# A change to a kernel

A Trainium2 kernel in Tile. Each change is traced through the code before it is run; then its result is given, and at the end why.

## The inputs

From the reference program:

~~~python
D_MODEL = 2048
BATCH = 1
SEQ = 512
DEPTH = 1
HEAD_DIM = 64
A_HEADS = 8
A_WIDTH = A_HEADS * HEAD_DIM
DILATED_PAIRS = ((128, 1), (512, 4), (2048, 16))
B_WIDTH = 512
CONV_WIDTH = 31
C_Q_HEADS = 16
C_KV_HEADS = 2
C_WIDTH = C_Q_HEADS * HEAD_DIM
C_WINDOW = 128
MIX_WIDTH = A_WIDTH + B_WIDTH + C_WIDTH
IN_WIDTHS = (A_WIDTH, A_WIDTH, A_WIDTH,
             B_WIDTH, B_WIDTH,
             C_WIDTH, C_KV_HEADS * HEAD_DIM, C_KV_HEADS * HEAD_DIM)
IN_WIDTH = sum(IN_WIDTHS)
D_FF = -(-(8 * D_MODEL) // (3 * 256)) * 256
BLOCK = 128
EPS = 1e-6
kernel_name = "hybrid_dilated_conformer_swa_sink_block"
_drawn_inputs = setup_inputs
def setup_inputs(seed: int = 0) -> dict:
    key = jax.random.key(seed)
    ks = jax.random.split(key, 17)
    f32 = jnp.float32
    nrm = lambda k, shp: jax.random.normal(k, shp, dtype=f32)
    return {
        "x": nrm(ks[0], (BATCH, SEQ, D_MODEL)),
        "norm1_g": 1.0 + 0.02 * nrm(ks[1], (DEPTH, D_MODEL)),
        "w_in": nrm(ks[2], (DEPTH, D_MODEL, IN_WIDTH)) * D_MODEL ** -0.5,
        "a_q_g": 1.0 + 0.02 * nrm(ks[3], (DEPTH, HEAD_DIM)),
        "a_k_g": 1.0 + 0.02 * nrm(ks[4], (DEPTH, HEAD_DIM)),
        "conv_w": nrm(ks[5], (DEPTH, CONV_WIDTH, B_WIDTH)) * CONV_WIDTH ** -0.5,
        "conv_b": 0.02 * nrm(ks[6], (DEPTH, B_WIDTH)),
        "conv_ln_g": 1.0 + 0.02 * nrm(ks[7], (DEPTH, B_WIDTH)),
        "conv_ln_b": 0.02 * nrm(ks[8], (DEPTH, B_WIDTH)),
        "c_q_g": 1.0 + 0.02 * nrm(ks[9], (DEPTH, HEAD_DIM)),
        "c_k_g": 1.0 + 0.02 * nrm(ks[10], (DEPTH, HEAD_DIM)),
        "c_sinks": 0.5 * nrm(ks[11], (DEPTH, C_Q_HEADS)),
        "w_out": nrm(ks[12], (DEPTH, MIX_WIDTH, D_MODEL)) * MIX_WIDTH ** -0.5,
        "norm2_g": 1.0 + 0.02 * nrm(ks[13], (DEPTH, D_MODEL)),
        "w_gate": nrm(ks[14], (DEPTH, D_MODEL, D_FF)) * D_MODEL ** -0.5,
        "w_up": nrm(ks[15], (DEPTH, D_MODEL, D_FF)) * D_MODEL ** -0.5,
        "w_down": nrm(ks[16], (DEPTH, D_FF, D_MODEL)) * D_FF ** -0.5,
    }
def setup_inputs(seed=0):
    import zlib
    import numpy as np
    out = dict(_drawn_inputs(seed))
    spreads = {}
    factors = {'norm1_g': 6.191,
     'a_q_g': 8.0,
     'a_k_g': 8.0,
     'conv_b': 17.287,
     'conv_ln_g': 35.366,
     'conv_ln_b': 36.42,
     'c_q_g': 8.0,
     'c_k_g': 8.0,
     'c_sinks': 200.0,
     'norm2_g': 12.438}
    for name, (base, spread) in spreads.items():
        noise = np.random.default_rng([zlib.crc32(name.encode()), seed]).standard_normal(out[name].shape)
        drawn = base * np.exp(spread * noise) if base else spread * noise
        out[name] = __import__('jax').numpy.asarray(drawn.astype(out[name].dtype))
    for name, factor in factors.items():
        out[name] = (out[name] * factor).astype(out[name].dtype)
    return out
~~~

## The kernel

This version passes the check below. Parts that the changes do not touch are left out, as marked.

~~~python
from collections import defaultdict
from contextlib import ExitStack
import concourse.bass as bass
import concourse.tile as tile
from concourse import mybir
from concourse._compat import with_exitstack
from concourse.masks import make_identity
F32 = mybir.dt.float32
F32R = mybir.dt.float32r
I32 = mybir.dt.int32
AF = mybir.ActivationFunctionType
ALU = mybir.AluOpType
P = 128
T = 512
NT = T // P
D = 2048
KT = D // P
HD = 64
HALF = (slice(0, HD), slice(HD, 2 * HD))
EPS = 1e-6
BIG = -1.0e30
NF = 44
F_CHUNKS = [44]
N_IN = 30
HEAD4 = 4
TAPS = 31
NB = 4
OUT_ORDER = (list(range(16)), [n + o for n in range(6) for o in (0, 8)] + [6, 7, 14, 15])
TAP_TICKS = 1.72
SQ, VD, TD, EV = 3, 4, 2, 1
C_TICKS = (1, 6, 2, 2, 2, 2, 5, 1, 3)
A_TICKS = (0, 8, 2, 1, 3, 1, 3, 1, 2)
PROJ = ("bu0 bg0 bu1 bg1 cv ck cq0 bu2 cq3 cq1 cq5 bu3 cq2 bg2 cq7 "
        "bg3 ak2 cq4 ak0 av0 cq6 aq0 ak1 av1 aq1 av2 aq2 ak3 av3 aq3").split()
ROWS = "c0 c1 c2 c4 c5 c3 c7 c6 a0 a1 b2 b1 b0 b3 a2 a3".split()
N_SLOTS = 75
RAW_PLAIN = "22b sb 21 22a 11 sa 12".split()
RAW_BUFS = 7
RAW_EARLY = 5
SPLIT_BUFS = 3
X_AHEAD = 8
SPLIT_AHEAD = 2
ORDER = (5, 1, 7, 6, 2, 4, 3)
TH = T // 2
NJ = KT // 2
NP = NF // 2
GU_ORDER = [*range(1, 5), *range(6, NP), 0, 5]
STAY = (0, 5)
_A = [0, 0, 0, 0, 1, 2, 3, 4]
_B = [n + 5 for n in range(8)]
_C = [n + 13 for n in range(8)]
DOWN = [(n, *w) for ab in (zip(_A, _B), zip(_B, _C)) for n, w in enumerate(ab)]
DOWN += [(0, 13, 18), *((n, 13 + n, NP + _A[n]) for n in (3, 2, 1, 4, 5, 6, 7)), (0, 18, NP)]
FROM = [min(w[1] for w in DOWN[t:]) for t in range(len(DOWN))]
UP_TO = [max(end, 21 if n == 0 and 13 <= first else 0) for n, first, end in DOWN]
UP_TO = [max(UP_TO[:t + 1]) for t in range(len(DOWN))]
LAST = {n: t for t, (n, _, _) in enumerate(DOWN)}
FIRST = {n: t for t, (n, _, _) in reversed([*enumerate(DOWN)])}
LAID = (5, 7, 6, 4, 3, 1, 2)
C_G1, C_G2, C_CW, C_CB, C_LG, C_LB, C_QK, C_SINK, C_ALL = 0, 16, 32, 156, 160, 164, 168, 172, 188
class Ticks:
    def __init__(self):
        self.now = 0
        self.due = defaultdict(list)
    def after(self, n, fn, *args):
        self.due[self.now + n].append((fn, args))
    def tick(self):
        for fn, args in self.due.pop(self.now, []):
            fn(*args)
        self.now += 1
    def drain(self):
        while self.due:
            self.tick()
class Heads(dict):
    def __init__(self, shared):
        super().__init__()
        self.shared = shared
    def __missing__(self, key):
        return self.shared[key]
@with_exitstack
def kernel_body(ctx: ExitStack, tc: tile.TileContext, xT, wi, wo, wgu, wd, cst_in, outT):
    nc = tc.nc
    cp = ctx.enter_context(tc.tile_pool(name="consts", bufs=1))
    wp = ctx.enter_context(tc.tile_pool(name="weights", bufs=1))
    sp = ctx.enter_context(tc.tile_pool(name="slots", bufs=N_SLOTS))
    ctx.enter_context(tc.manual_schedule())
    psum = {}
    def open_banks(**pools):
        if psum:
            psum.pop("stack").close()
        psum["stack"] = ctx.enter_context(ExitStack())
        for name, bufs in pools.items():
            psum[name] = psum["stack"].enter_context(
                tc.tile_pool(name=f"{name}{len(pools)}", bufs=bufs, space=bass.MemoryType.PSUM))
    open_banks(banks=8)
    ticks = Ticks()
    def slot(name, dt=F32, cols=T):
        return sp.tile([P, cols], dt, name=name, tag="s")
    def bank(name, cols=T):
        return psum["banks"].tile([P, cols], F32, name=name, tag="b")
    units = [wi[0][:, :T], wi[0][:, T:]] + [wi[u] for u in range(1, 2 * N_IN)]
    units += [wo[2 * n + half] for half in range(2) for n in OUT_ORDER[half]]
    entries, works = [], []
    sums = defaultdict(list)
    first_sum = []
    raws, held = {}, {}
    def take(buf, key, n=1024):
        assert buf not in held
        held[buf] = key
        raws[key] = (wp.tile([P, 1024], F32, name=f"w{key}", tag=f"raw{buf}", bufs=1), n)
        return raws[key][0]
    def drop(key):
        for buf in [b for b, k in held.items() if k == key]:
            held.pop(buf)
        return raws.pop(key)
    for u, unit in enumerate(units):
        entries.append((RAW_PLAIN[u % RAW_BUFS], u, [unit]))
        works.append((u, True, nc.vector))
    def group(name, m, n, blocks):
        key = {k: (k, name) for k in ("11", "12", "21", "22", "s")}
        for k in ("21", "22", "11", "12"):
            entries.append((k + "ab"[m] if k == "22" else k, key[k], blocks[k]))
        u = len(works)
        def add(to, a, b, last=None):
            def go():
                if to == a:
                    out = raws[key[to]][0]
                else:
                    out = take("s" + "ab"[m], key[to], n)
                nc.gpsimd.tensor_add(out[:, :n], raws[key[a]][0][:, :n], raws[key[b]][0][:, :n])
                if last:
                    drop(key[last])
            return go
        sums[u - 4].append(add("s", "21", "22"))
        sums[u - 3].append(add("21", "21", "11"))
# ... lines 136 to 139 left out
    for p in GU_ORDER:
        for m in range(2):
            group(f"{'gu'[m]}{p}", m, 1024, {f"{i + 1}{k + 1}": [wgu[4 * (p + i * NP) + 2 * m + k]]
                                             for i in range(2) for k in range(2)})
    def down_block(n, half, first, end):
        parts = [(first, min(end, NP)), (0, end - NP)] if first < NP else [(first - NP, end - NP)]
        return [bass.AP(tensor=wd.tensor, offset=wd.offset + (n * P * NF + half * NP + a) * P,
                        ap=[[NF * P, P], [1, (b - a) * P]]) for a, b in parts if b > a]
    for t, (n, first, end) in enumerate(DOWN):
        group(f"d{t}", t % 2, (end - first) * P, {f"{i + 1}{k + 1}": down_block(n + 8 * i, k, first, end)
                                                  for i in range(2) for k in range(2)})
    splits, nears = {}, {}
    at = {"entry": 0, "split": 0, "use": 0}
    def pump(limit):
        while at["entry"] < len(entries) and len(raws) < limit and entries[at["entry"]][0] not in held:
            buf, key, parts = entries[at["entry"]]
            t, o = take(buf, key, sum(p.shape[-1] for p in parts)), 0
            for part in parts:
                nc.sync.dma_start(t[:, o:o + part.shape[-1]], part)
                o += part.shape[-1]
            at["entry"] += 1
    def near_of(u, t, n):
        if u not in nears:
            nears[u] = psum["high"].tile([P, 1024], F32R, name=f"wn{u}", tag="h")
            nc.scalar.copy(nears[u][:, :n], t[:, :n])
    def split_up_to(i):
        while at["split"] <= min(i, len(works) - 1):
# ... lines 167 to 169 left out
            hi = wp.tile([P, 1024], F32R, name=f"wh{u}", tag="hi", bufs=SPLIT_BUFS)
            lo = wp.tile([P, 1024], F32R, name=f"wl{u}", tag="lo", bufs=SPLIT_BUFS)
            if eng or "high" not in psum:
                eng = eng or nc.vector
                nc.scalar.copy(hi[:, :n], t[:, :n])
                eng.tensor_sub(lo[:, :n], t[:, :n], hi[:, :n].bitcast(F32))
            else:
                near_of(u, t, n)
                near = nears.pop(u)
                nc.scalar.copy(hi[:, :n], t[:, :n])
                nc.vector.tensor_sub(lo[:, :n], t[:, :n], near[:, :n].bitcast(F32))
            splits[u] = (hi, lo)
            at["split"] += 1
    def sums_now():
        for fn in sums.pop(at["use"], ()):
            fn()
    def next_unit(ahead=SPLIT_AHEAD):
        sums_now()
        u = at["use"]
        at["use"] += 1
        split_up_to(u + ahead)
        pump(RAW_EARLY if u < 20 else RAW_BUFS)
        return splits.pop(u)
    def mm3(out, wh, wl, xh, xl, start, stop):
        nc.tensor.matmul(out, wh, xh, start=start, stop=False)
        nc.tensor.matmul(out, wh, xl, start=False, stop=False)
        nc.tensor.matmul(out, wl, xh, start=False, stop=stop)
    cst = cp.tile([P, C_ALL], F32, name="cst")
    nc.scalar.dma_start(cst, cst_in)
    xs = []
    def load_first(k):
        x = slot(f"x{k}")
        nc.sync.dma_start(x, xT[k])
        xs.append(x)
# ... lines 204 to 208 left out
    nhalf = cp.tile([P, 8], F32, name="nhalf")
    nc.vector.memset(nhalf, -0.5)
    early = cp.tile([P, 1], F32, name="early")
    nc.scalar.activation(early, nhalf[:, :1], AF.Square)
    ident = cp.tile([P, P], F32, name="ident")
    make_identity(nc, ident)
    ones = cp.tile([P, 1], F32, name="ones")
    nc.vector.memset(ones, 1.0)
    bones = cp.tile([P, 2], F32, name="bones")
# ... lines 218 to 220 left out
    def col(i):
        return cst[:, i:i + 1]
    def stat_rows(out, src, rhs):
        for i in range(NT):
            nc.tensor.matmul(out[:, i], src[:, i * P:(i + 1) * P], rhs, start=True, stop=True)
    def spread(src4, name, b=None):
        b = bank(name) if b is None else b
        for i in range(NT):
            nc.tensor.transpose(b[:, i * P:(i + 1) * P], src4[:, i:i + 1].to_broadcast([P, P]), ident)
        return b
    def small(name, cols=NT):
        return cp.tile([P, cols], F32, name=name, tag="small", bufs=24)
# ... lines 233 to 235 left out
    gqk = cp.tile([P, 2], F32, name="gqk")
    nsink = cp.tile([P, 16], F32, name="nsink")
    di = slot("di", I32)
    nc.gpsimd.iota(di, pattern=[[-1, T]], base=3 * P, channel_multiplier=1)
    di2 = slot("di2", I32)
    nc.gpsimd.iota(di2[:, :2 * P], pattern=[[-1, 2 * P]], base=P, channel_multiplier=1)
    def masks():
        df, m4, r = slot("df"), slot("m4", I32), slot("r")
        nc.vector.tensor_copy(df, di)
        nc.vector.tensor_single_scalar(m4, di, 3, op=ALU.bitwise_and)
        nc.vector.tensor_scalar(r, m4, 0.0, None, op0=ALU.is_equal)
        nc.vector.scalar_tensor_tensor(mult_a, df, 128.0, r, op0=ALU.is_le, op1=ALU.add)
        nc.vector.tensor_single_scalar(m4, di, 15, op=ALU.bitwise_and)
        nc.vector.tensor_scalar(r, m4, 0.0, None, op0=ALU.is_equal)
        nc.vector.tensor_add(mult_a, mult_a, r)
        nc.vector.scalar_tensor_tensor(mult_a, df, 0.0, mult_a, op0=ALU.is_ge, op1=ALU.mult)
        nc.vector.tensor_scalar(bias_a, mult_a, 0.0, BIG, op0=ALU.is_equal, op1=ALU.mult)
        nc.vector.tensor_copy(df[:, :2 * P], di2[:, :2 * P])
        nc.vector.tensor_scalar(r[:, :2 * P], df[:, :2 * P], 127.0, None, op0=ALU.is_le)
        nc.vector.scalar_tensor_tensor(r[:, :2 * P], df[:, :2 * P], 0.0, r[:, :2 * P], op0=ALU.is_ge, op1=ALU.mult)
        nc.vector.tensor_scalar(bias_c, r[:, :2 * P], 0.0, BIG, op0=ALU.is_equal, op1=ALU.mult)
        for i in range(2):
            nc.vector.scalar_tensor_tensor(gqk[:, i:i + 1], col(C_QK + 2 * i), 8.0, col(C_QK + 2 * i + 1),
                                           op0=ALU.mult, op1=ALU.mult)
        nc.vector.tensor_scalar(nsink, cst[:, C_SINK:C_SINK + 16], -1.0, None, op0=ALU.mult)
    h_hi, h_lo = [], []
    ssum = slot("ssum")
    def scaled(x, g, tag, k):
        hi, lo = slot(f"{tag}h{k}", F32R), slot(f"{tag}l{k}", F32R)
        nc.scalar.activation(hi, x, AF.Copy, scale=g)
        nc.vector.scalar_tensor_tensor(lo, x, g, hi.bitcast(F32), op0=ALU.mult, op1=ALU.subtract)
        return hi, lo
    def add_square(acc, x, k, tag, eng=nc.gpsimd):
        if k == 0:
            nc.scalar.activation(acc, x, AF.Square)
        else:
            sq = slot(f"{tag}{k}")
            nc.scalar.activation(sq, x, AF.Square)
            eng.tensor_add(acc, acc, sq)
    def token_scale(acc, n, name, b=None):
        b = bank(name, NT) if b is None else b
        stat_rows(b[:, :, None], acc, ones)
        v, r = small(name + "v"), small(name + "r")
        nc.vector.tensor_scalar(v, b, 1.0 / n, EPS, op0=ALU.mult, op1=ALU.add)
        nc.gpsimd.tensor_tensor(r, v, nhalf[:, :NT], op=ALU.pow)
        return v, r
    g4 = [bank(f"in{j}") for j in range(HEAD4)]
    h_hl = {}
    for k in range(2):
        h_hl[k] = scaled(xs[k], col(C_G1 + k), "h", k)
        split_up_to(k)
    pump(RAW_EARLY)
    add_square(ssum, xs[0], 0, "sq")
    for k in range(KT):
        if k < 2 or k % 2 == 0:
            wh, wl = next_unit()
            o = 0
        if k + X_AHEAD < KT:
            load_first(k + X_AHEAD)
        if k + 2 < KT:
            h_hl[k + 2] = scaled(xs[k + 2], col(C_G1 + k + 2), "h", k + 2)
        if k + 1 < KT:
            add_square(ssum, xs[k + 1], k + 1, "sq")
        hi, lo = h_hl.pop(k)
        h_hi.append(hi)
        h_lo.append(lo)
        for j in range(HEAD4):
            mm3(g4[j], wh[:, o:o + P], wl[:, o:o + P], hi, lo, k == 0, k == KT - 1)
            o += P
    xs = None
    c64 = cp.tile([P, NT], F32, name="c64")
    r1b = slot("r1b")
    v1, r1 = token_scale(ssum, D, "n1")
    nc.vector.tensor_scalar(c64, v1, HD * EPS, None, op0=ALU.mult)
    masks()
    def project(name):
        b = bank(name)
        for half in range(2):
            wh, wl = next_unit()
            for kk in range(8):
                k = 8 * half + kk
                s = slice(kk * P, (kk + 1) * P)
                mm3(b, wh[:, s], wl[:, s], h_hi[k], h_lo[k], k == 0, k == KT - 1)
                if kk % 2 == 1:
                    ticks.tick()
        return b
    def spread_r1():
        b = spread(r1, "r1s")
        nc.scalar.copy(r1b, b)
    hconv, yconv = {}, {}
    def glu(j, bu, bg):
        t = slot(f"bg{j}")
        nc.vector.tensor_mul(t, bg, r1b)
        nc.scalar.activation(t, t, AF.Sigmoid)
        u = slot(f"bu{j}")
        nc.vector.tensor_mul(u, bu, r1b)
        nc.gpsimd.tensor_mul(u, u, t)
        hconv[j] = u
    def tap(j, i):
        w = TAPS - 1 - i
        c = col(C_CW + j * TAPS + w)
        if i == 0:
            yconv[j] = slot(f"y{j}")
            nc.vector.tensor_scalar(yconv[j], hconv[j], c, col(C_CB + j), op0=ALU.mult, op1=ALU.add)
        else:
            nc.vector.scalar_tensor_tensor(yconv[j][:, i:], hconv[j][:, :T - i], c, yconv[j][:, i:],
                                           op0=ALU.mult, op1=ALU.add)
        if i == TAPS - 1:
            hconv.pop(j)
    ln = {}
    def ln_sum():
        s = slot("lns")
        nc.vector.tensor_add(s, yconv[0], yconv[1])
        nc.vector.tensor_add(s, s, yconv[2])
        nc.vector.tensor_add(s, s, yconv[3])
        ln["s"] = s
    def ln_mean():
        b = bank("lnm", NT)
        stat_rows(b[:, :, None], ln.pop("s"), ones)
        ln["mu"] = small("mu")
        nc.vector.tensor_scalar(ln["mu"], b, 1.0 / 512, None, op0=ALU.mult)
    def ln_center():
        b = spread(ln["mu"], "mus")
        for j in range(NB):
            nc.vector.tensor_sub(yconv[j], yconv[j], b)
    def ln_square():
        ln["s"] = slot("lnv")
        for j in range(NB):
            add_square(ln["s"], yconv[j], j, "lq", nc.vector)
    def ln_var():
        ln["r"] = token_scale(ln.pop("s"), 512, "lv")[1]
    def ln_out(mix):
        b = spread(ln["r"], "lrs")
        for j in range(NB):
            nc.vector.tensor_mul(yconv[j], yconv[j], b)
        for j in range(NB):
            nc.scalar.activation(yconv[j], yconv[j], AF.Silu, bias=col(C_LB + j), scale=col(C_LG + j))
            mix[f"b{j}"] = yconv[j]
    def head_scales(b, name, then):
        raw = slot(name + "raw")
        nc.scalar.copy(raw, b)
        def flip():
            b2 = bank(name + "f")
            for i in range(NT):
                nc.tensor.transpose(b2[:, i * P:(i + 1) * P], raw[:, i * P:(i + 1) * P], ident)
            ticks.after(1, square, b2)
        def square(b2):
            sq = slot(name + "sq")
            nc.scalar.activation(sq, b2, AF.Square)
            ticks.after(1, total, sq)
        def total(sq):
            v = cp.tile([P, NT, 2], F32, name=name + "v", tag="hsv", bufs=3)
            nc.vector.tensor_reduce(v.rearrange("p a b -> p (a b)"), sq.rearrange("p (a b) -> p a b", b=HD),
                                    axis=mybir.AxisListType.X, op=ALU.add)
            nc.vector.tensor_add(v, v, c64[:, :, None].to_broadcast([P, NT, 2]))
            ticks.after(1, power, v)
        def power(v):
            r = cp.tile([P, NT, 2], F32, name=name + "r", tag="hsr", bufs=4)
            nc.gpsimd.tensor_tensor(r, v, nhalf.rearrange("p (a b) -> p a b", b=2), op=ALU.pow)
            then(r)
        ticks.after(SQ, flip)
        return raw
    def do_q(box, b, name):
        def then(r):
            box["rq"] = r
        raw = head_scales(b, name, then)
        box["q at"] = ticks.now + SQ + 4
        q = box["q"] = [slot(f"{name}{h}", F32R) for h in range(2)]
        def high():
            hi = slot(f"{name}hi", F32R)
            nc.scalar.copy(hi, raw)
            ticks.after(1, low, hi)
        def low(hi):
            lo = slot(f"{name}lo", F32R)
            nc.vector.tensor_sub(lo, raw, hi.bitcast(F32))
            for h in range(2):
                nc.sync.dma_start(q[h][HALF[h]].bitcast(F32), hi[HALF[h]].bitcast(F32))
                nc.sync.dma_start(q[h][HALF[1 - h]].bitcast(F32), lo[HALF[h]].bitcast(F32))
        ticks.after(1, high)
    def do_k(box, b, name, gi):
        def then(r):
            ticks.after(2, widen, r)
# ... lines 418 to 420 left out
        def widen(r):
            wide = slot(name + "wide")
            nc.scalar.copy(wide.rearrange("p (a b c) -> p a b c", a=NT, b=2),
                           r[:, :, :, None].to_broadcast([P, NT, 2, HD]))
            ticks.after(1, flip, wide)
        def flip(wide):
            b2 = bank(name + "t")
            for i in range(NT):
                nc.tensor.transpose(b2[:, i * P:(i + 1) * P], wide[:, i * P:(i + 1) * P], ident)
            ticks.after(1, scale, b2)
        def scale(b2):
            for h in range(2):
                both.append(slot(f"{name}{h}"))
                nc.vector.scalar_tensor_tensor(both[h][HALF[h]], raw[HALF[h]], gqk[HALF[h], gi:gi + 1], b2[HALF[h]],
                                               op0=ALU.mult, op1=ALU.mult)
            ticks.after(1, twin)
        def twin():
            for h in range(2):
                nc.sync.dma_start(both[h][HALF[1 - h]], both[h][HALF[h]])
            ticks.after(TD, high)
        def high():
            box["k"] = [(slot(f"{name}h{h}", F32R), slot(f"{name}l{h}", F32R)) for h in range(2)]
            for h in range(2):
                nc.scalar.copy(box["k"][h][0], both[h])
            ticks.after(1, low)
        def low():
            for h, (hi, lo) in enumerate(box["k"]):
                nc.vector.tensor_sub(lo, both[h], hi.bitcast(F32))
    def do_v(box, b, name):
        vs = slot(name + "s")
        nc.vector.tensor_mul(vs, b, r1b)
        def flip():
            b2 = bank(name + "t")
            for i in range(NT):
                nc.tensor.transpose(b2[:, i * P:(i + 1) * P], vs[:, i * P:(i + 1) * P], ident)
            ticks.after(1, high, b2.rearrange("p (a b c) -> p a b c", a=NT, b=2))
        def high(src):
            box["v"] = [slot(f"{name}{h}", F32R).rearrange("p (a b c) -> p a b c", a=NT, b=2) for h in range(2)]
            for h in range(2):
                nc.scalar.copy(box["v"][h][:, :, h], src[:, :, h])
            ticks.after(1, low, src)
        def low(src):
            for h, v in enumerate(box["v"]):
                nc.vector.tensor_sub(v[:, :, 1 - h], src[:, :, h], v[:, :, h].bitcast(F32))
        box["v at"] = ticks.now + VD + 3
        ticks.after(VD, flip)
    UNITS = {
# ... lines 468 to 470 left out
    TBANKS = {
# ... lines 472 to 475 left out
    def attention(kind, box, mix, mi, heads):
# ... lines 477 to 482 left out
        def head(h):
            es = {}
            d = cp.tile([P, 4, NT], F32, name=f"{name}d{h}", tag="soft", bufs=6)
            mx, nm, den, rd = (d[:, i] for i in range(4))
            banks = {}
            def scores(u):
                q = box["q"][h]
                kh, kl = box["k"][h]
                b = banks[u] = bank(f"{name}s{h}{u}")
                for i, k0, n, o in us[u]:
                    qs, ks = slice(i * P, (i + 1) * P), slice(k0, k0 + n)
                    nc.tensor.matmul(b[:, o:o + n], q[:, qs], kh[:, ks], start=True, stop=False)
                    nc.tensor.matmul(b[:, o:o + n], q[:, qs], kl[:, ks], start=False, stop=True)
            def top(u):
                b, rq = banks[u], box["rq"]
                s = slice(us[u][0][0], us[u][-1][0] + 1)
                for i, k0, n, o in reversed(us[u]):
                    nc.vector.tensor_tensor_reduce(b[:, o:o + n], b[:, o:o + n], mask[:, mw - n:],
                                                   op0=ALU.add, op1=ALU.max, scale=1.0, scalar=-3.0e38,
                                                   accum_out=mx[:, i:i + 1])
                nc.vector.scalar_tensor_tensor(nm[:, s], mx[:, s], -1.0, rq[:, s, h], op0=ALU.mult, op1=ALU.mult)
                if kind == "c":
                    nc.vector.tensor_scalar(nm[:, s], nm[:, s], nsink[:, heads[h]:heads[h] + 1], None, op0=ALU.min)
            def exps(u):
                b, rq = banks.pop(u), box["rq"]
                e = es[u] = slot(f"{name}e{h}{u}")
                s = slice(us[u][0][0], us[u][-1][0] + 1)
                for i, k0, n, o in us[u]:
                    acc = dict(accum_out=den[:, i:i + 1]) if kind == "c" else {}
                    nc.scalar.activation(e[:, o:o + n], b[:, o:o + n], AF.Exp, bias=nm[:, i:i + 1],
                                         scale=rq[:, i, h:h + 1], **acc)
                if kind == "c":
                    nc.scalar.activation(mx[:, s], nm[:, s], AF.Exp, bias=col(C_SINK + heads[h]))
            def norm(u):
                e = es[u]
                s = slice(us[u][0][0], us[u][-1][0] + 1)
                if kind == "c":
                    nc.vector.tensor_add(den[:, s], den[:, s], mx[:, s])
                else:
                    for i, k0, n, o in us[u]:
                        nc.vector.scalar_tensor_tensor(e[:, o:o + n], e[:, o:o + n], 1.0, mult_a[:, T - n:],
                                                       op0=ALU.mult, op1=ALU.mult, accum_out=den[:, i:i + 1])
                nc.vector.reciprocal(rd[:, s], den[:, s])
                for i, k0, n, o in us[u]:
                    nc.gpsimd.tensor_scalar(e[:, o:o + n], e[:, o:o + n], rd[:, i:i + 1], None, op0=ALU.mult)
            ph, pl = {}, {}
            def block(i, j):
                for u, un in enumerate(us):
                    for ii, k0, n, o in un:
                        if ii == i:
                            f = o + j * P - k0
                            return es[u][:, f:f + P]
            def flip(t):
                b = bank(f"{name}t{h}{t}")
                o = 0
                for j, i0, i1 in TBANKS[kind][t]:
                    for i in range(i0, i1 + 1):
                        nc.tensor.transpose(b[:, o:o + P], block(i, j), ident)
                        o += P
                ticks.after(ev, high, t, b, o)
            def high(t, b, o):
                ph[t] = slot(f"{name}ph{h}{t}", F32R)
                nc.scalar.copy(ph[t][:, :o], b[:, :o])
                ticks.after(EV, low, t, b, o)
            def low(t, b, o):
                pl[t] = slot(f"{name}pl{h}{t}", F32R)
                nc.vector.tensor_sub(pl[t][:, :o], b[:, :o], ph[t][:, :o].bitcast(F32))
            def weigh():
                b = bank(f"{name}o{h}")
                vals = box["v"][h]
                first = True
                for t, tb in enumerate(TBANKS[kind]):
                    o = 0
                    for j, i0, i1 in tb:
# ... lines 557 to 565 left out
            def out_high(b):
                if h == 0:
                    st["mix"] = slot(f"mix_{mi}")
                nc.scalar.copy(st["mix"][HALF[h]], b[HALF[1 - h]])
                ticks.after(EV, out_rows, b)
            def out_rows(b):
                m = st["mix"]
                nc.vector.tensor_add(m[HALF[h]], m[HALF[h]], b[HALF[h]])
                if h == 1:
                    mix[mi] = m
                    if late:
                        ticks.after(1, split_mix, mi)
            at_v = (len(us) - 1) * step + s1 + sx + s2 + fl + len(TBANKS[kind]) - 1 + ev + EV + we
            t0 = max(ticks.now + ready, head_at[0], box["q at"] - s1, box["k at"], box["v at"] - at_v)
            head_at[0] = t0 + every
            t0 -= ticks.now
            for u in range(len(us)):
                tu = t0 + u * step
                ticks.after(tu, scores, u)
                ticks.after(tu + s1, top, u)
                ticks.after(tu + s1 + sx, exps, u)
                ticks.after(tu + s1 + sx + s2, norm, u)
            for t in range(len(TBANKS[kind])):
                ticks.after(t0 + (len(us) - 1) * step + s1 + sx + s2 + fl + t, flip, t)
            ticks.after(t0 + at_v, weigh)
        head(0)
        head(1)
    mix, late = {}, []
    m_hi, m_lo = {}, {}
    def split_mix(name):
        if name not in m_hi:
            m = mix.pop(name)
            hi, lo = slot(f"mh_{name}", F32R), slot(f"ml_{name}", F32R)
            nc.scalar.copy(hi, m)
            nc.vector.tensor_sub(lo, m, hi.bitcast(F32))
            m_hi[name], m_lo[name] = hi, lo
    ticks.after(1, spread_r1)
    ticks.after(2, glu, 0, g4[0], g4[1])
    ticks.after(2, glu, 1, g4[2], g4[3])
    g4 = None
    taps = [(j, i) for j in range(NB) for i in range(TAPS)]
    for n, (j, i) in enumerate(taps):
        ticks.after(3 + int(n * TAP_TICKS), tap, j, i)
    t_ln = 4 + int(len(taps) * TAP_TICKS)
    ticks.after(t_ln, ln_sum)
    ticks.after(t_ln + 2, ln_mean)
    ticks.after(t_ln + 4, ln_center)
    ticks.after(t_ln + 6, ln_square)
    ticks.after(t_ln + 9, ln_var)
    ticks.after(t_ln + 12, ln_out, mix)
    shared = {}
    boxes = {"c": shared}
    part = {}
    for name in PROJ[HEAD4:]:
        kind, what, j = name[0], name[1], name[2:]
        if name == PROJ[-1]:
            for n, row in enumerate(ROWS[:2]):
                ticks.after(4 + n, split_mix, row)
        b = project(name)
        if kind == "b":
            part[what + j] = b
            if what == "g":
                ticks.after(0, glu, int(j), part.pop("u" + j), part.pop("g" + j))
            continue
        if kind == "c":
            box = Heads(shared) if j else shared
        else:
            box = boxes.setdefault(j, {})
        if what == "k":
            do_k(box, b, name, 1 if kind == "c" else 0)
        elif what == "v":
            do_v(box, b, name)
        else:
            do_q(box, b, name)
        if what == "q":
            if kind == "a":
                boxes.pop(j)
            attention(kind, box, mix, kind + j, (int(j), int(j) + 8) if kind == "c" else None)
    b = box = boxes = shared = None
    x2 = {}
    ssum2 = slot("ssum2")
    xr = {}
    def load_x(i):
        if i < KT:
            n = OUT_ORDER[0][i]
            xr[n] = slot(f"xr{n}")
            nc.sync.dma_start(xr[n], xT[n])
    ops = {}
    x2d = {n: tc.dram_tile([P, T], F32, name=f"x2d{n}") for n in range(KT)}
    def halves(t):
        return t[:, :TH], t[:, TH:]
    def operand(q, j, src):
        t = ops[q, j] = slot(f"h{q}_{j}", F32R)
        hi, lo = halves(t)
        nc.scalar.copy(hi, src)
        nc.vector.tensor_sub(lo, src, hi.bitcast(F32))
    h2, tops = {}, {}
    def residual(n, b, half):
        if half == 0:
            t = x2[n] = xr.pop(n)
            nc.vector.tensor_add(t, t, b)
            return
        t = x2[n]
        nc.vector.tensor_add(t, t, b)
        nc.sync.dma_start(x2d[n], t)
        if n < KT - 1:
            ticks.after(0, scale_x2, n)
        else:
            scale_x2(n)
    def scale_x2(n):
        t = x2.pop(n)
        h2[n], sq = slot(f"h2_{n}"), slot(f"sr{n}")
        nc.scalar.activation(h2[n], t, AF.Copy, scale=col(C_G2 + n))
        nc.scalar.activation(sq if n else ssum2, t, AF.Square)
        if n < KT - 1:
            ticks.after(1, add_x2, n, sq)
        else:
            add_x2(n, sq)
    def add_x2(n, sq):
        j = n % NJ
        eng = nc.gpsimd if n < KT - 2 else nc.vector
        if n < NJ:
            tops[j] = slot(f"ta{j}")
            (h11, h12), n1 = halves(h2[j]), tops[j][:, :TH]
            eng.tensor_sub(n1, h11, h12)
            ticks.after(1, operands, j, (1, h11), (5, n1))
        else:
            (h11, h12), (h21, h22) = halves(h2.pop(j)), halves(h2.pop(n))
            ta, tb = tops.pop(j), slot(f"tb{j}")
            n3, (n2, n4) = ta[:, TH:], halves(tb)
            eng.tensor_sub(n3, h12, h22)
            eng.tensor_sub(n2, n3, h11)
            eng.tensor_add(n4, n2, h21)
            soon = n < KT - 1
            ticks.after(soon, operands, j, (7, n3), (6, n2), (2, h21))
            ticks.after(1 + soon, operands, j, (4, n4), (3, h22))
        if n == NJ - 1:
            ticks.after(4, nc.vector.tensor_add, ssum2, ssum2, sq)
        elif n:
            ticks.after(1 if eng is nc.gpsimd else 2, eng.tensor_add, ssum2, ssum2, sq)
    def operands(j, *made):
        for q, src in made:
            operand(q, j, src)
    def split_rows(k):
        for name in ROWS[k:k + 3]:
            if name in mix:
                split_mix(name)
    def first_two(*ns):
        two = [(bank(f"o0_{n}"), *next_unit(SPLIT_AHEAD - i)) for i, n in enumerate(ns)]
        for k in range(8):
            row = ROWS[k]
            while row not in m_hi and row not in mix:
                ticks.tick()
            split_rows(k)
            s = slice(k * P, (k + 1) * P)
            for b, wh, wl in two:
                mm3(b, wh[:, s], wl[:, s], m_hi[row], m_lo[row], k == 0, k == 7)
            ticks.tick()
        for i, n in enumerate(ns):
            residual(n, two[i][0], 0)
            load_x(i + 2)
    load_x(0)
    load_x(1)
    late.append(True)
    for half in range(2):
        for i, n in enumerate(OUT_ORDER[half]):
            if half == 0 and i < 2:
                if i == 0:
                    first_two(*OUT_ORDER[0][:2])
                continue
            if half == 1 and i == 2:
                ticks.drain()
                b = None
                open_banks(banks=4, high=2)
            b = bank(f"o{half}_{n}")
            wh, wl = next_unit()
            if half == 1 and i == KT - 1:
                first_sum.pop()()
            for kk in range(8):
                k = 8 * half + kk
                row = ROWS[k]
                while row not in m_hi and row not in mix:
                    ticks.tick()
                split_rows(k)
                s = slice(kk * P, (kk + 1) * P)
                mm3(b, wh[:, s], wl[:, s], m_hi[row], m_lo[row], kk == 0, kk == 7)
                if kk % 4 == 3 or i == 0 or (half == 1 and n == KT - 1 and kk % 2):
                    ticks.tick()
            if half == 1 and i == KT - 1:
                for u in range(at["split"], at["split"] + 2):
                    near_of(u, *raws[works[u][0]])
            residual(n, b, half)
            if half == 0:
                load_x(i + 2)
                if i >= 8 and ROWS[i] in mix:
                    split_mix(ROWS[i])
        for row in ROWS[8 * half:8 * half + 8]:
            if half == 0:
                m_hi.pop(row), m_lo.pop(row)
    m_hi = m_lo = r1b = mult_a = bias_a = bias_c = None
    r2b = cp.tile([P, 3 * TH], F32, name="r2b")
    R_12, R_21, R_1, R_2 = r2b[:, :T], r2b[:, TH:], r2b[:, :TH], r2b[:, TH:T]
    n2 = {}
    outs = [bank(f"out{i}") for i in range(4)]
    def norm2a():
        n2["b"] = psum["high"].tile([P, 1024], F32, name="n2s", tag="h")
        n2["r"] = token_scale(ssum2, D, "n2", n2["b"][:, :NT])[1]
    def norm2b():
        b = spread(n2["r"], "r2s", n2.pop("b")[:, T:])
        nc.scalar.copy(R_12, b)
        nc.scalar.copy(r2b[:, T:], b[:, :TH])
    acts = {}
    od = {p: tc.dram_tile([P, 7 * T], F32, name=f"od{p}") for p in range(NP)}
    evacs, extras = [], []
    flip = [1]
    def run(queue):
        for fn, *args in queue.pop(0) if queue else ():
            fn(*args)
    def later(n, fn, *args, queue=evacs):
        while len(queue) <= n:
            queue.append([])
        queue[n].append((fn, *args))
    class Block:
        def __init__(self, name, m):
            self.name = name
            self.banks = dict(zip((5, 1, 7, 6), outs if m == 0 else (outs[3], outs[1], outs[2], outs[0])))
            self.banks.update({3: self.banks[5], 4: self.banks[7], 2: self.banks[1]})
        def multiply(self, q, w, xs, first=0, last=True):
            wh, wl = w
            b = self.banks[q]
            at = [(x, slice(j * P, (j + 1) * P)) for j, x in enumerate(xs, first)]
            begin = first == 0 and q in (5, 1, 6, 7)
            for low in ((0, 1) if flip[0] else (1, 0)):
# ... lines 799 to 806 left out
        def both(self, q, out):
            nc.vector.tensor_reduce(out, self.banks[q].rearrange("p (a b) -> p b a", a=2),
                                    axis=mybir.AxisListType.X, op=ALU.add)
        def add(self, q, out, first=None, sign=nc.vector.tensor_add):
            main, rest = halves(self.banks[q])
            sign(out, out if first is None else first, main)
            sign(out, out, rest)
    class Wide(Block):
        def __init__(self, p, m, gate):
            super().__init__(f"{'gu'[m]}{p}", m)
            self.p, self.gate = p, gate
        def done(self, q):
# ... lines 819 to 826 left out
            elif q == 6:
                self.add(6, self.u2, self.u1)
                nc.gpsimd.tensor_sub(self.r[:, :TH], self.r[:, :TH], self.u2)
            elif q == 2:
                self.both(2, self.r[:, TH:])
                self.finish(self.r, self.gate and self.gate.r)
            elif q == 4:
                c21 = self.l[:, TH:]
                main, rest = halves(self.banks[4])
                nc.vector.tensor_sub(c21, main, self.u2)
                nc.vector.tensor_add(c21, c21, rest)
# ... lines 838 to 845 left out
        def finish(self, t, gate):
            nc.gpsimd.tensor_mul(t, t, gate if gate is not None else R_21)
            if gate is None:
                later(0, nc.scalar.activation, t, t, AF.Silu, queue=extras)
                later(1, nc.gpsimd.tensor_mul, t, t, R_21, queue=extras)
        def sums1(self):
            self.gate = None
            self.ta, self.tb = slot(f"{self.name}ta"), slot(f"{self.name}tb")
            (c12, c21), (c22, c11), (n1, n3) = halves(self.l), halves(self.r), halves(self.ta)
            nc.gpsimd.tensor_sub(n1, c11, c12)
            nc.gpsimd.tensor_sub(n3, c12, c22)
        def sums2(self):
            (c12, c21), (c22, c11) = halves(self.l), halves(self.r)
            (n1, n3), (n2, n4) = halves(self.ta), halves(self.tb)
            nc.gpsimd.tensor_sub(n2, n3, c11)
            nc.gpsimd.tensor_add(n4, n2, c21)
        def piece(self, at, src):
            n = src.shape[-1] // TH
            near = psum["high"].tile([P, 1024], F32R, name=f"{self.name}n{at}", tag="h")[:, :n * TH]
# ... lines 865 to 875 left out
        def piece1(self):
            self.piece(0, self.ta)
        def piece2(self):
            self.piece(2, self.tb)
            self.ta = self.tb = None
        def piece3(self):
            self.piece(4, self.r)
        def piece4(self):
            self.piece(6, self.l[:, TH:])
            self.l = self.r = None
    y = {}
    yd = {n: tc.dram_tile([P, T], F32, name=f"yd{n}") for n in range(KT)}
    def load_y(t):
        if t < len(DOWN):
            k = DOWN[t][0]
            for n in (k, k + 8):
                if t > FIRST[k]:
                    y[t, n] = slot(f"y{t}_{n}")
                    nc.sync.dma_start(y[t, n], yd[n])
                if t == LAST[k]:
                    x2[n] = slot(f"x2_{n}")
                    nc.sync.dma_start(x2[n], x2d[n])
    class Down(Block):
        def __init__(self, t):
            super().__init__(f"d{t}", t % 2)
            self.n = DOWN[t][0]
            self.out = outT if t == LAST[self.n] else yd
            self.tail = t == len(DOWN) - 1
            self.first = t == FIRST[self.n]
            pair = (self.n, self.n + 8)
            self.y1, self.y2 = [slot(f"y{t}_{n}") if self.first else y.pop((t, n)) for n in pair]
            if t == LAST[self.n]:
                for n, into in zip(pair, (self.y1, self.y2)):
                    later(1, nc.gpsimd.tensor_add, into, into, x2.pop(n), queue=extras)
        def store(self, n, t, cols):
            def go():
                nc.sync.dma_start(self.out[n][:, cols], t[:, cols])
            if self.tail:
                go()
            else:
                later(0, go, queue=extras)
        def done(self, q):
            one, two = slice(0, TH), slice(TH, T)
            if q == 1:
                self.u = slot(f"{self.name}u")
                self.u1, self.u2 = halves(self.u)
                self.both(1, self.u1)
            elif q == 7:
                if self.first:
                    self.both(7, self.y2[:, two])
                else:
                    self.add(7, self.y2[:, two])
                self.add(5, self.y2[:, two], sign=nc.vector.tensor_sub)
            elif q == 6:
                self.add(6, self.u2, self.u1)
                nc.gpsimd.tensor_sub(self.y2[:, two], self.y2[:, two], self.u2)
                if not self.first:
                    nc.gpsimd.tensor_sub(self.y2[:, one], self.y2[:, one], self.u2)
                    nc.gpsimd.tensor_add(self.y1[:, two], self.y1[:, two], self.u2)
                    self.u = self.u1 = self.u2 = None
                self.store(self.n + 8, self.y2, two)
            elif q != 5:
                t, n, cols = {2: (self.y1, self.n, one), 4: (self.y2, self.n + 8, one), 3: (self.y1, self.n, two)}[q]
                out = t[:, cols]
                if not self.first:
# ... lines 941 to 946 left out
                else:
                    main, rest = halves(self.banks[q])
                    nc.vector.tensor_sub(out, main, self.u2)
                    nc.vector.tensor_add(out, out, rest)
                self.store(n, t, cols)
    def load_act(q, pairs):
        for j in pairs:
            if j in STAY or (q, j) in acts:
                continue
            acts[q, j] = slot(f"a{q}_{j}", F32R)
            at = LAID.index(q)
            nc.sync.dma_start(acts[q, j].bitcast(F32), od[j % NP][:, at * T:(at + 1) * T])
    blk = gate = None
    for g in range(2 * NP + len(DOWN)):
# ... lines 961 to 965 left out
        else:
            n, first, end = DOWN[t]
            blk = Down(t)
        for i, q in enumerate(ORDER):
            sums_now()
            run(evacs)
            w = next_unit()
            if g == 0 and ticks.due:
                for first in (0, NJ // 2):
# ... lines 975 to 984 left out
            if t == -1:
                for j in range(NJ):
                    ops.pop((q, j))
                if i < len(ORDER) - 2:
                    later(1 if i < len(ORDER) - 3 else 3, load_act, ORDER[i + 2], range(*DOWN[0][1:]), queue=extras)
            elif 0 <= t < len(DOWN) - 1:
                for j in range(FROM[t], FROM[t + 1]):
                    acts.pop((q, j))
                later(1, load_act, q, range(UP_TO[t], UP_TO[t + 1]), queue=extras)
            if t >= -1 and i == 3:
# ... lines 995 to 1000 left out
def _layout(i):
# ... lines 1002 to 1006 left out
    at = {"a": {"q": 0, "k": 512, "v": 1024}, "b": {"u": 1536, "g": 2048}, "c": {"k": 3584, "v": 3712}}
    tiles = []
    for name in PROJ:
        kind, what, j = name[0], name[1], int(name[2:] or 0)
        if kind + what == "cq":
            o = 2560 + HD * j
            tiles.append([*range(o, o + HD), *range(o + 8 * HD, o + 9 * HD)])
        else:
            o = at[kind][what] + P * j
            tiles.append(range(o, o + P))
    cols = np.concatenate([np.asarray(list(t)) for t in tiles])
    w = w[:, :, cols].reshape(KT, P, N_IN, P)
    head = w[:, :, :HEAD4].reshape(8, 2, P, HEAD4, P).transpose(0, 2, 1, 3, 4).reshape(8, P, 1024)
    rest = w[:, :, HEAD4:].reshape(2, 8, P, N_IN - HEAD4, P).transpose(3, 0, 2, 1, 4).reshape(-1, P, 1024)
    wi = np.concatenate([head, rest])
    rows = []
    for name in ROWS:
        kind, j = name[0], int(name[1:])
        if kind == "c":
            o = 1024 + HD * j
# ... lines 1027 to 1032 left out
    gu = [f[n][0].reshape(2, 8, P, NF, P).transpose(3, 0, 2, 1, 4) for n in ("w_gate", "w_up")]
    wgu = np.ascontiguousarray(np.stack(gu, axis=1)).reshape(4 * NF, P, 1024)
    wd, at = [], 0
    for n in F_CHUNKS:
        part = f["w_down"][0][at * P:(at + n) * P].reshape(n, P, KT, P)
        wd.append(part.transpose(2, 1, 0, 3).reshape(-1))
        at += n
    wd = np.concatenate(wd).reshape(NF * P, D)
    def per_channel(v, n):
        return v.reshape(n, P).T
    def per_dim(v):
        return np.tile(v, 2)[:, None]
# ... lines 1045 to 1051 left out
    assert cst.shape == (P, C_ALL)
    return {"xT": xT, "wi": wi, "wo": wo, "wgu": wgu, "wd": wd, "cst": np.ascontiguousarray(cst)}
def kernel(**inputs):
    import numpy as np
# ... lines 1056 to 1059 left out
    args = [nc.dram_tensor(n, a.shape, mybir.dt.from_np(a.dtype), kind="ExternalInput").ap()
            for n, a in arrays.items()]
    out = nc.dram_tensor("out_T", (KT, P, T), F32, kind="ExternalOutput").ap()
    with tile.TileContext(nc) as tc:
        kernel_body(tc, *args, out)
    r = run_bass_kernel_spmd(nc, [arrays], core_ids=[0])
    got = r.results[0]["out_T"].reshape(D, T)
    return np.ascontiguousarray(got.T).reshape(1, T, D)
~~~

## The check

Each version is built for the chip and then run in the instruction-level simulator with its race detector on. The run must end, and the outputs must be finite and agree with the reference within bounds. A version can fail by a data race, a semaphore race, a deadlock, NaN or inf, wrong values, a read of memory that it has not written, or a refusal by the build. The simulator fills memory that was never written with NaN and refuses most reads of bytes that still belong to an earlier tile. Tile gives a tile its slot at its first write; tiles of one tag take their slots in the order in which the code first writes them, while other ready work may be reordered; a deadlock over slots is found when the kernel is built.

## Change 1, to the kernel above

~~~diff
--- before.py
+++ after.py
@@ -34,6 +34,7 @@
         "bg3 ak2 cq4 ak0 av0 cq6 aq0 ak1 av1 aq1 av2 aq2 ak3 av3 aq3").split()
 ROWS = "c0 c1 c2 c4 c5 c3 c7 c6 a0 a1 b2 b1 b0 b3 a2 a3".split()
 N_SLOTS = 75
+COLUMN_BANKS = 3
 RAW_PLAIN = "22b sb 21 22a 11 sa 12".split()
 RAW_BUFS = 7
 RAW_EARLY = 5
@@ -86,18 +87,21 @@
     ctx.enter_context(tc.manual_schedule())
     psum = {}
     def open_banks(**pools):
-        if psum:
+        if "stack" in psum:
             psum.pop("stack").close()
         psum["stack"] = ctx.enter_context(ExitStack())
         for name, bufs in pools.items():
             psum[name] = psum["stack"].enter_context(
                 tc.tile_pool(name=f"{name}{len(pools)}", bufs=bufs, space=bass.MemoryType.PSUM))
-    open_banks(banks=8)
+    psum["tiles"] = ctx.enter_context(tc.tile_pool(name="tiles", bufs=COLUMN_BANKS, space=bass.MemoryType.PSUM))
+    open_banks(banks=8 - COLUMN_BANKS)
     ticks = Ticks()
     def slot(name, dt=F32, cols=T):
         return sp.tile([P, cols], dt, name=name, tag="s")
     def bank(name, cols=T):
         return psum["banks"].tile([P, cols], F32, name=name, tag="b")
+    def column(name):
+        return psum["tiles"].tile([P, T], F32, name=name, tag="c")
     units = [wi[0][:, :T], wi[0][:, T:]] + [wi[u] for u in range(1, 2 * N_IN)]
     units += [wo[2 * n + half] for half in range(2) for n in OUT_ORDER[half]]
     entries, works = [], []
@@ -279,7 +283,7 @@
         nc.vector.tensor_scalar(v, b, 1.0 / n, EPS, op0=ALU.mult, op1=ALU.add)
         nc.gpsimd.tensor_tensor(r, v, nhalf[:, :NT], op=ALU.pow)
         return v, r
-    g4 = [bank(f"in{j}") for j in range(HEAD4)]
+    g4 = [(column if j < COLUMN_BANKS else bank)(f"in{j}") for j in range(HEAD4)]
     h_hl = {}
     for k in range(2):
         h_hl[k] = scaled(xs[k], col(C_G1 + k), "h", k)
@@ -309,7 +313,7 @@
     nc.vector.tensor_scalar(c64, v1, HD * EPS, None, op0=ALU.mult)
     masks()
     def project(name):
-        b = bank(name)
+        b = column(name)
         for half in range(2):
             wh, wl = next_unit()
             for kk in range(8):
@@ -323,14 +327,14 @@
         b = spread(r1, "r1s")
         nc.scalar.copy(r1b, b)
     hconv, yconv = {}, {}
-    def glu(j, bu, bg):
+    def glu_u(j, bu):
+        u = hconv[j] = slot(f"bu{j}")
+        nc.vector.tensor_mul(u, bu, r1b)
+    def glu(j, bg):
         t = slot(f"bg{j}")
         nc.vector.tensor_mul(t, bg, r1b)
         nc.scalar.activation(t, t, AF.Sigmoid)
-        u = slot(f"bu{j}")
-        nc.vector.tensor_mul(u, bu, r1b)
-        nc.gpsimd.tensor_mul(u, u, t)
-        hconv[j] = u
+        nc.gpsimd.tensor_mul(hconv[j], hconv[j], t)
     def tap(j, i):
         w = TAPS - 1 - i
         c = col(C_CW + j * TAPS + w)
@@ -600,8 +604,9 @@
             nc.vector.tensor_sub(lo, m, hi.bitcast(F32))
             m_hi[name], m_lo[name] = hi, lo
     ticks.after(1, spread_r1)
-    ticks.after(2, glu, 0, g4[0], g4[1])
-    ticks.after(2, glu, 1, g4[2], g4[3])
+    for j in range(2):
+        ticks.after(2, glu_u, j, g4[2 * j])
+        ticks.after(2, glu, j, g4[2 * j + 1])
     g4 = None
     taps = [(j, i) for j in range(NB) for i in range(TAPS)]
     for n, (j, i) in enumerate(taps):
@@ -615,7 +620,6 @@
     ticks.after(t_ln + 12, ln_out, mix)
     shared = {}
     boxes = {"c": shared}
-    part = {}
     for name in PROJ[HEAD4:]:
         kind, what, j = name[0], name[1], name[2:]
         if name == PROJ[-1]:
@@ -623,9 +627,7 @@
                 ticks.after(4 + n, split_mix, row)
         b = project(name)
         if kind == "b":
-            part[what + j] = b
-            if what == "g":
-                ticks.after(0, glu, int(j), part.pop("u" + j), part.pop("g" + j))
+            ticks.after(0, glu if what == "g" else glu_u, int(j), b)
             continue
         if kind == "c":
             box = Heads(shared) if j else shared
@@ -698,7 +700,7 @@
             eng.tensor_add(n4, n2, h21)
             soon = n < KT - 1
             ticks.after(soon, operands, j, (7, n3), (6, n2), (2, h21))
-            ticks.after(1 + soon, operands, j, (4, n4), (3, h22))
+            ticks.after(2, operands, j, (4, n4), (3, h22))
         if n == NJ - 1:
             ticks.after(4, nc.vector.tensor_add, ssum2, ssum2, sq)
         elif n:
@@ -711,7 +713,7 @@
             if name in mix:
                 split_mix(name)
     def first_two(*ns):
-        two = [(bank(f"o0_{n}"), *next_unit(SPLIT_AHEAD - i)) for i, n in enumerate(ns)]
+        two = [(column(f"o0_{n}"), *next_unit(SPLIT_AHEAD - i)) for i, n in enumerate(ns)]
         for k in range(8):
             row = ROWS[k]
             while row not in m_hi and row not in mix:
@@ -736,8 +738,8 @@
             if half == 1 and i == 2:
                 ticks.drain()
                 b = None
-                open_banks(banks=4, high=2)
-            b = bank(f"o{half}_{n}")
+                open_banks(banks=4 - COLUMN_BANKS, high=2)
+            b = column(f"o{half}_{n}")
             wh, wl = next_unit()
             if half == 1 and i == KT - 1:
                 first_sum.pop()()
@@ -766,7 +768,7 @@
     r2b = cp.tile([P, 3 * TH], F32, name="r2b")
     R_12, R_21, R_1, R_2 = r2b[:, :T], r2b[:, TH:], r2b[:, :TH], r2b[:, TH:T]
     n2 = {}
-    outs = [bank(f"out{i}") for i in range(4)]
+    outs = [(column if i < COLUMN_BANKS else bank)(f"out{i}") for i in range(4)]
     def norm2a():
         n2["b"] = psum["high"].tile([P, 1024], F32, name="n2s", tag="h")
         n2["r"] = token_scale(ssum2, D, "n2", n2["b"][:, :NT])[1]
~~~

### Trace

1. The diff, hunk by hunk.
- `COLUMN_BANKS = 3`: a new constant.
- `open_banks` tests `"stack" in psum`; a permanent PSUM pool `tiles` (3 bufs) is opened, then `banks=8 - COLUMN_BANKS`; `column(name)` makes [P, T] F32 tiles with tag `c`.
- `g4`: in0, in1 and in2 become columns; in3 stays a bank.
- `project`: its result becomes a column.
- `glu` is split into `glu_u(j, bu)` and `glu(j, bg)`; the product goes into `hconv[j]` in place.
- The first four results get `ticks.after(2, glu_u ...)` and `ticks.after(2, glu ...)`.
- `part` is gone; each `b` result is queued at tick 0.
- `add_x2`: the last `operands` call is always 2 ticks away.
- `first_two` and the output loop take columns; the second `open_banks` has `banks=4 - COLUMN_BANKS, high=2`.
- `outs`: three columns and one bank.

2. PSUM space. A [P, T] F32 tile is 512 × 4 = 2048 bytes, one bank. Phase one holds 3 + 5 = 8 banks. In phase two a `high` tile is [P, 1024] F32R, two banks, so 3 + 1 + 2 × 2 = 8. The Trainium skill's PSUM page gives 8 banks per partition. The space fits in both phases.

3. Pool closing. Does `if "stack" in psum` still close the right pool? At the first call `psum` already holds `tiles`, so the old `if psum` would have popped a missing key; the new test avoids that. At the second call the inner stack closes only `banks`, which was opened after `tiles`. `psum["banks"]` is then replaced. Last-opened, first-closed holds.

4. Operands. Matmuls write columns; `nc.vector.tensor_mul(u, bu, r1b)` has one PSUM input and one SBUF input, and its output is in SBUF. `nc.gpsimd.tensor_mul(hconv[j], hconv[j], t)` touches SBUF only. GpSimd still has no PSUM operand. Legal.

5. The value of `hconv[j]`. Is it read by a tap between `glu_u` and `glu`? Taps start at tick 3, and channel 0 is finished at tick 2, `glu_u` first in the list. For j = 2 the first tap is at 3 + int(62 × 1.72) = 109. Counting eight ticks per projection from `cv`, `bu2` takes ticks 24 to 31 and `bg2` takes 72 to 79, so `glu(2)` is issued near tick 80. For j = 3 the tap is at 3 + int(93 × 1.72) = 162, while `bg3` ends at tick 95. Every tap follows the gate product.

6. Column use at the first trips. The first writes, in code order, are in0, in1 and in2 at k = 0 of the `for k in range(KT)` loop, filling all three slots of tag `c`. The fourth column is the one for `PROJ[4]`, `cv`. Its first write is the first `mm3(b, ...)` in `project("cv")`, at half 0, kk 0. Which instructions free a slot?

7. The first slot to come back is in0's. Its last reader is `glu_u(0, g4[0])`, queued by `ticks.after(2, glu_u, j, g4[2 * j])` while `ticks.now` is 0. `tick()` runs `due[now]` and then increments. The ticks in `project` come at `if kk % 2 == 1`: kk 1 runs due[0], kk 3 runs due[1], kk 5 runs due[2]. So `spread_r1` is issued after kk 3, and the readers of in0, in1 and in2 after kk 5. In the code all of them follow eighteen matmuls into the `cv` column.

8. Could the readers run anyway while the PE waits at the first `cv` matmul? `glu_u` reads `r1b`, written by `nc.scalar.copy(r1b, b)` in `spread_r1`. That `b` comes from `nc.tensor.transpose(...)` in `spread`, four transposes on the PE, issued after the matmuls of kk 0 to 3. The Trainium skill's TensorE page says that the matmuls start and complete in program order and that only weight loads are pulled ahead; a transpose is a matmul with transpose mode. A PE stopped at kk 0 therefore does not reach those transposes.

9. The cycle: the `cv` matmul needs a `c` slot; the slot needs `glu_u(0)`; that needs `r1b`; that needs transposes behind the `cv` matmul on the same queue. In the old code this place had in0 to in3, n1, `cv` and r1s, at most seven banks of eight under one tag, so `cv` got a free slot. The in3 bank does not help: it belongs to tag `b`.

10. Could the builder move the transposes before the `cv` matmul? r1 is ready work and r1s has a bank of its own tag, so a reordering scheduler could do it, and slot order within `c` would not forbid it. The body, however, is inside `ctx.enter_context(tc.manual_schedule())`, and the whole `Ticks` machinery places instructions by code position, which points to the issue order being the written one. How `manual_schedule` treats blocked work is not printed; this is the one uncertainty.

11. Middle trips. After `cv`, projections hold a column briefly: q and k copy with `nc.scalar.copy(raw, b)` at once, v multiplies at once, and `b` results are read at the next tick, after kk 1 of the following projection. At most two columns are live, so three suffice.

12. Banks with five slots. Scores, flips, `weigh` and key transposes share the five. The timing names inside `attention` are partly left out, so the peak cannot be counted; no finding here.

13. Last trips. `first_two` holds two columns until its `residual` calls; later outputs free theirs in the same trip. `outs` writes three columns and one bank after the residuals read theirs, and `norm2a` and `norm2b` use `high`. The `ticks.after(2, operands, j, (4, n4), (3, h22))` change moves products 4 and 3 one tick later only for n = 15; these are sixth and seventh in `ORDER`, and the draining loop for g = 0 is partly left out. No fault shows.

14. Weighing. The space sum, operands and gate order hold. The fault met first is the fourth column: its write is placed before the only work that frees a column, with PE work in the chain. With the written order kept, the cycle exists on every run and should be reported as a slot deadlock at build. A pass remains possible if the scheduler hoists the r1 transposes, or fail elsewhere through the five banks, also as a deadlock. The forecast is a deadlock.

Verdict before the run: it deadlocks (chance of passing: 27 in 100).

### Result

The version deadlocked.

~~~text
DeadlockException: Deadlock detected!
Tile cv_544 (needed by I-551, InstMatmult from kernel.py::198) is waiting for a slot of tag 'c' of pool 'tiles' (bufs=3); all of that tag's slots are held by in0_125, in1_126, in2_127.
Tile w19_667 (needed by I-668, InstDMACopy from kernel.py::162) is waiting for a slot of tag 'rawsa' of pool 'weights' (bufs=1); all of that tag's slots are held by w12_352.
If the tiles on a line above must be live at the same time, raise bufs= for their tag or give some of them another tag.
  line 1065, in kernel: with tile.TileContext(nc) as tc:
~~~

## Trying a fix

Steps 6 to 9 found it: I-551 needs a slot of tag 'c' for cv_544, while in0_125, in1_126 and in2_127 hold all three. w19_667 behind w12_352 is likely a consequence. One column must stay free for cv; in2 moves to tag b.

~~~diff
--- before.py
+++ after.py
@@ -284,5 +284,5 @@
         nc.gpsimd.tensor_tensor(r, v, nhalf[:, :NT], op=ALU.pow)
         return v, r
-    g4 = [(column if j < COLUMN_BANKS else bank)(f"in{j}") for j in range(HEAD4)]
+    g4 = [(column if j < COLUMN_BANKS - 1 else bank)(f"in{j}") for j in range(HEAD4)]
     h_hl = {}
     for k in range(2):
~~~

With in0 and in1 as columns, cv takes the third slot and the PE reaches the r1 transposes. Tag b then holds in2, in3, n1 and r1s, four of five. All four inputs are read at tick 2, before ck needs a column. The remaining risk is that attention needs more than five banks at once, a deadlock that the first one could have hidden. Chance of passing: 66 in 100.

The patched version passed the check.

The pass confirms that the patch cures the fault and that three columns and five banks end this build without a deadlock; the patched version was not run on a chip. "One column must stay free for cv" holds only for the written order: placing `spread_r1` and the readers before `project("cv")` was another possible cure, not run. The patch gives up only in2's place among the columns.

## Why change 1 failed

The deciding rule, from the message and the code: a tile gets its slot at its first write, so under a manual schedule, where the work that releases a tag's slots lies behind the waiting instruction on its own queue, the tag must have a slot free at that point, or the releasing work must be written earlier. Before the change the first four results, `cv` and the statistics shared one tag of eight banks, and a slot was free at this point.

On a chip. The build stops while the instructions are being ordered, so no program exists and nothing reaches a chip.

The trace in hindsight. Steps 6 to 9 decided it and hold. Step 10 left open whether the scheduler would hoist the r1 transposes under `manual_schedule`; the result settles that they did not get ahead here. Step 12 could not count the peak in the five banks because `attention` is partly left out; the patched version keeps `banks=8 - COLUMN_BANKS`, so five suffice in this build, with in2 and in3 there at the start. The three columns of step 11 also suffice there.

To carry over. When tiles move to a tag with fewer slots under a manual schedule, count the tiles already live when the next one is first written. If they fill the tag, check that whatever frees a slot, including transposes on the PE queue, does not lie behind that write.
